# A change to a kernel

A Trainium2 kernel in raw Bass. Each change is traced through the code before it is run; then its result is given, and at the end why.

## The inputs

From the reference program:

~~~python
D_MODEL = 1024
BATCH = 1
SEQ = 512
DEPTH = 2
DEC_BATCH = 8
DEC_SEQ = 8
PAST_LEN = 2048
PAGE_SIZE = 128
N_A = DEPTH // 2
N_B = DEPTH - N_A
CONV_WIDTH = 31
D_FF = 4 * D_MODEL
PLE_DIM = 256
N_HEADS = 8
QK_NOPE = 128
QK_ROPE = 64
V_HEAD = 128
KV_LORA = 512
Q_LORA = 768
ROPE_THETA = 10000.0
Q_BLOCK = 128
EPS = 1e-6
SM_SCALE = (QK_NOPE + QK_ROPE) ** -0.5
kernel_name = 'yoco_conformer_mla_decoder_step'
_drawn_inputs = setup_inputs
def setup_inputs(seed: int = 0) -> dict:
    key = jax.random.key(seed)
    ks = iter(jax.random.split(key, 48))
    def nrm(shape, scale):
        return jax.random.normal(next(ks), shape, jnp.float32) * scale
    def gain(shape):
        return 1.0 + nrm(shape, 0.05)
    n_pages = PAST_LEN // PAGE_SIZE
    n_used = DEC_BATCH * n_pages
    n_phys = n_used + n_used // 4
    page_table = jax.random.permutation(next(ks), n_phys)[:n_used].reshape(DEC_BATCH, n_pages).astype(jnp.int32)
    return {
        'x_prompt': nrm((BATCH, SEQ, D_MODEL), 1.0),
        'x_sample': nrm((DEC_BATCH, DEC_SEQ, D_MODEL), 1.0),
        'state_conv': nrm((N_A, DEC_BATCH, CONV_WIDTH - 1, D_MODEL), 1.0),
        'cache_kv_latent': nrm((n_phys, PAGE_SIZE, KV_LORA), 1.0),
        'cache_k_rope': nrm((n_phys, PAGE_SIZE, QK_ROPE), 1.0),
        'page_table': page_table,
        'p_prompt': nrm((DEPTH, BATCH, SEQ, PLE_DIM), 1.0),
        'p_sample': nrm((DEPTH, DEC_BATCH, DEC_SEQ, PLE_DIM), 1.0),
        'norm_mix_pre': gain((DEPTH, D_MODEL)),
        'norm_mix_post': gain((DEPTH, D_MODEL)),
        'norm_ff_pre': gain((DEPTH, D_MODEL)),
        'norm_ff_post': gain((DEPTH, D_MODEL)),
        'conv_pw1': nrm((N_A, D_MODEL, 2 * D_MODEL), D_MODEL ** -0.5),
        'conv_dw': nrm((N_A, CONV_WIDTH, D_MODEL), CONV_WIDTH ** -0.5),
        'conv_dw_bias': nrm((N_A, D_MODEL), 0.01),
        'conv_ln_g': gain((N_A, D_MODEL)),
        'conv_ln_b': nrm((N_A, D_MODEL), 0.01),
        'conv_pw2': nrm((N_A, D_MODEL, D_MODEL), D_MODEL ** -0.5),
        'kv_in_norm': gain((D_MODEL,)),
        'w_dkv': nrm((D_MODEL, KV_LORA + QK_ROPE), D_MODEL ** -0.5),
        'kv_norm': gain((KV_LORA,)),
        'w_uk': nrm((KV_LORA, N_HEADS, QK_NOPE), KV_LORA ** -0.5),
        'w_uv': nrm((KV_LORA, N_HEADS, V_HEAD), KV_LORA ** -0.5),
        'w_dq': nrm((N_B, D_MODEL, Q_LORA), D_MODEL ** -0.5),
        'q_norm': gain((N_B, Q_LORA)),
        'w_uq': nrm((N_B, Q_LORA, N_HEADS * (QK_NOPE + QK_ROPE)), Q_LORA ** -0.5),
        'w_o': nrm((N_B, N_HEADS * V_HEAD, D_MODEL), (N_HEADS * V_HEAD) ** -0.5),
        'w_up': nrm((DEPTH, D_MODEL, D_FF), D_MODEL ** -0.5),
        'w_down': nrm((DEPTH, D_FF, D_MODEL), D_FF ** -0.5),
        'ple_proj': nrm((DEPTH, PLE_DIM, D_MODEL), PLE_DIM ** -0.5),
        'ple_gate': nrm((DEPTH, D_MODEL, D_MODEL), D_MODEL ** -0.5),
    }
def setup_inputs(seed=0):
    import zlib
    import numpy as np
    out = dict(_drawn_inputs(seed))
    spreads = {}
    factors = {'conv_dw_bias': 2.947, 'conv_ln_b': 6.042}
    for name, (base, spread) in spreads.items():
        noise = np.random.default_rng([zlib.crc32(name.encode()), seed]).standard_normal(out[name].shape)
        drawn = base * np.exp(spread * noise) if base else spread * noise
        out[name] = __import__('jax').numpy.asarray(drawn.astype(out[name].dtype))
    for name, factor in factors.items():
        out[name] = (out[name] * factor).astype(out[name].dtype)
    return out
~~~

## The kernel

This version passes the check below. Parts that the changes do not touch are left out, as marked.

~~~python
from contextlib import ExitStack
import numpy as np
import concourse.bass as bass
from concourse import mybir
F32 = mybir.dt.float32
F32R = mybir.dt.float32r
I32 = mybir.dt.int32
ACT = mybir.ActivationFunctionType
ALU = mybir.AluOpType
AX = mybir.AxisListType
P = 128
D = 1024
KT = D // P
TP, TS = 512, 64
T = TP + TS
# ... lines 16 to 22 stand in the diff
NCH = FF // P // FC
PLE = 256
NH, DN, DR, DV = 8, 128, 64, 128
CL, QL = 512, 768
PAGES, PAGE = 16, 128
# ... lines 28 to 31 left out
SLOT = 4 * (CL + DR)
# ... lines 33 to 41 left out
PHASES = [("pw1", 8, KT, 2, 2), ("pw2", 4, KT, 2, 1), ("mlp0", 4 * NCH, 0, 0, 1), ("ple0", 1, 2, 8, 1),
          ("gate0", 4, KT, 2, 1), ("dkv", 3, KT, 2, (1, 1, 2)), ("dq", 3, KT, 2, 1),
          ("uq", 6, QL // P, 2, (2, 2, 2, 2, 4, 4)), ("kvh", 4, CL // P, 0, 2), ("cache", 32, 0, 0, 8), ("uv", 2, CL // P, 0, 1), ("wo", 4, KT, 2, 1),
          ("mlp1", 4 * NCH, 0, 0, 1), ("ple1", 1, 2, 8, 1), ("gate1", 4, KT, 2, 1)]
RAW0, DENSE0, UNIT0, UNITS = {}, {}, {}, {}
PARTS, KIND = [], []
_d = _u = 0
for _n, _s, _k, _t, _parts in PHASES:
    RAW0[_n], DENSE0[_n], UNIT0[_n] = len(PARTS), _d, _u
# ... lines 51 to 56 left out
STATS = [("x0", KT), ("lm", KT), ("lv", KT), ("y0", KT), ("x1", KT), ("m0", KT), ("x2", KT), ("ck", CL // P),
         ("cq", QL // P), ("y1", KT), ("x3", KT), ("m1", KT)]
NT = dict(STATS)
PAIRS = [(h, 2 * j + t) for j in range(4) for h in range(2) for t in range(2)]
def tiles_of(s):
    if s in ("y0", "y1", "ck", "cq"):
        return PAIRS[:2 * NT[s]]
    if s in ("x1", "x3"):
        return [(h, m) for m in range(KT) for h in range(2)]
    return [(h, m) for h in range(2) for m in range(NT[s])]
SUMS = [("x0", 0), ("x0", 1), ("lm", 0), ("lm", 1), ("lv", 0), ("lv", 1), ("y0", 0), ("y0", 1), ("x1", 0), ("x1", 1),
        ("m0", 0), ("m0", 1), ("x2", 0), ("x2", 1), ("ck", 0), ("ck", 1), ("cq", 0), ("cq", 1),
        ("y1", 0), ("y1", 1), ("x3", 0), ("x3", 1), ("m1", 0), ("m1", 1)]
# ... lines 70 to 96 left out
UP = 8
CHUNK = 24
def unit_of(st, h, m):
    u0 = UNIT0[EVACUATED[st]]
    if st in ("m0", "m1"):
        return u0 + CHUNK * (NCH - 1) + UP + 8 * (m // 4) + 4 * h + m % 4
    return u0 + 4 * (m // 2) + 2 * h + m % 2
def freed(u):
    return BANKS + u + 1
def decoder_step(nc, io):
    with ExitStack() as ctx:
# ... lines 108 to 111 left out
        bank = [ctx.enter_context(nc.psum_tensor(f"bank{i}", [P, 512], F32)) for i in range(8)]
# ... lines 113 to 115 left out
        Y = sb("Y", [P, KT, T])
# ... lines 117 to 119 left out
        acc, sq = sb("acc", [P, 2, H]), sb("sq", [P, 2, H])
        scaled, prod = sb("scaled", [P, 2, H]), sb("prod", [P, 2, H])
        root = sb("root", [P, 2, H])
# ... lines 123 to 127 left out
        S = sb("S", [P, 8064])
# ... lines 129 to 137 left out
        QR = S[:, 0:2304].rearrange("p (j t) -> p j t", j=4)
# ... lines 139 to 150 left out
        ukT = acc[:, :, :].rearrange("p a b -> p (a b)")[:, 0:TP]
        PB = [prod[:, :, :].rearrange("p a b -> p (a b)")[:, 0:TP],
              scaled[:, :, :].rearrange("p a b -> p (a b)")[:, 0:TP]]
        flat = {n: t[:, :, :].rearrange("p a b -> p (a b)") for n, t in
# ... lines 155 to 159 left out
        unit_done, bank_free = sem("unit_done"), sem("bank_free")
# ... lines 161 to 170 left out
        def half(t, m, h):
            return t[:, m, h * H:(h + 1) * H]
# ... lines 173 to 181 left out
        sw_sig, sw_lin, sw_val = sem("sw_sig"), sem("sw_lin"), sem("sw_val")
# ... lines 183 to 186 left out
        rope_in, rot_done, rope_step = sem("rope_in"), sem("rot_done"), sem("rope_step")
        kv_turned, kv_staged, kv_out, cs_done = sem("kv_turned"), sem("kv_staged"), sem("kv_out"), sem("cs_done")
# ... lines 189 to 201 left out
        SLABS = {n: s for n, s, *_ in PHASES}
# ... lines 203 to 215 left out
        v_mm, v_used, uk_mm, uk_used, ql_mm, ql_used = (sem("v_mm"), sem("v_used"), sem("uk_mm"), sem("uk_used"),
                                                        sem("ql_mm"), sem("ql_used"))
# ... lines 218 to 227 left out
        dve_step, dup_set, seen, qsr_zero = sem("dve_step"), sem("dup_set"), sem("seen"), sem("qsr_zero")
        qrs_mm, qrs_c, uv_mm, y_turned, y_copied_v, y_copied_a = (sem("qrs_mm"), sem("qrs_c"), sem("uv_mm"),
# ... lines 230 to 232 left out
        def cache_loads(sp):
            g0 = RAW0["cache"]
            with sp.Fori(0, NS) as i:
# ... lines 236 to 238 left out
                for j in range(RING):
# ... lines 240 to 243 left out
                    if j == 0:
                        sp.wait_ge(lo_done, DENSE0["kvh"] + 4)
# ... lines 246 to 255 left out
        def _(sp):
# ... lines 257 to 263 left out
            def free(g, i=0):
# ... lines 265 to 270 left out
                sp.wait_ge(lo_done, DENSE0[kind] + j + 1)
# ... lines 272 to 307 left out
            sp.dma_start(x_stage[0:TS], io["x_sample"].rearrange("s t c -> (s t) c")).then_inc(x_in, 16)
# ... lines 309 to 329 left out
            for j in range(3):
# ... lines 331 to 336 left out
                else:
                    for c in range(2):
                        sp.dma_start(slot(g, 0, KT * P).rearrange("p (k n) -> p k n", k=KT)[:, :, 64 * c:64 * c + 64],
                                     wk[:, :, CL:CL + DR]).then_inc(landed[g % RING], 16)
# ... lines 341 to 343 left out
            uq = io["w_uq"][0].rearrange("(k p) (h e) -> p k h e", p=P, h=NH)
# ... lines 345 to 369 left out
            dense("wo", io["w_o"][0], KT, 256)
            sp.wait_ge(a_lo, A("o", 1, NH - 1))
# ... lines 372 to 375 left out
        STAGES, GATHER = ("sq", "acc"), ("R2", "root")
        scratch = flat["acc"]
        NK, NKR = scratch[:, 0:32].rearrange("p (c t) -> p c t", c=4), scratch[0:DR, 32:40]
        SN, PN = scratch[0:64, 64:72], scratch[0:64, 72:80]
        TOP, NM, ALPHA, PSUMS, SUMQ = (scratch[0:64, 80 + 8 * k:88 + 8 * k] for k in range(5))
        QS = flat["prod"][:, 0:256].rearrange("p (c q) -> p c q", c=4)
        QSR = flat["prod"][:, 256:384].rearrange("p (r q) -> p r q", r=2)
# ... lines 383 to 389 stand in the diff
        floats = {"ple0": 2048, "ple1": 2048, "uq": 1536}
        def slab_size(d):
            g, k, j = dense_slabs[d]
            return 1024 if (k, j) == ("dkv", 2) else floats.get(k, 2048)
# ... lines 394 to 401 left out
        def used_at(d):
# ... lines 403 to 411 left out
            return unit_done, UNIT0[kind] + UNITS[kind] // SLABS[kind] * (j + 1)
        @block.scalar
        def _(act):
            def hi(d, i=None, per=16):
                s, v = landed_at(d)
                act.wait_ge(s, v if i is None else v + per * i)
                if d >= WRING:
                    s, v = used_at(d - WRING)
                    act.wait_ge(s, v if i is None else v + (16 if KIND[dense_slabs[d][0]][0] == "pw1" or d == 8
                                                            else CHUNK) * i)
                elif i is not None:
                    act.wait_ge(bank_free, BANKS + 16 * i)
                nc.scalar.activation(WH[:, d % WRING, 0:slab_size(d)], raw_of(d), ACT.Copy).then_inc(hi_done, 1)
            def square(st, h, m, src):
                before = prev(SQ, (st, h, m), 2)
                if before:
                    act.wait_ge(acc_done, ACC(*before))
                nc.scalar.activation(sq[:, SQ(st, h, m) % 2, :], src, ACT.Square).then_inc(sq_done, 1)
            def root_of(st, h):
                if st in SCALED_BY_INPUT:
                    act.wait_ge(row_step, ROW(st, h))
                    src = root[:, h, :]
# ... lines 434 to 444 left out
            def split(v, h, m, src):
                if v in read_before:
                    act.wait_ge(unit_done, unit_end(read_before[v], h))
                if v in ("g0", "g1"):
                    act.wait_ge(unit_done, UNIT0["mlp" + v[1]] + CHUNK * NCH)
                g = gain_of[v]
                if g:
                    nc.scalar.activation(half(AH, m, h), src, ACT.Copy, scale=gain(g, m)).then_inc(a_hi, 1)
                else:
                    nc.scalar.activation(half(AH, m, h), src, ACT.Copy).then_inc(a_hi, 1)
# ... lines 455 to 462 left out
            for name, n in GAINS:
                act.dma_start(flat["prod"][row:row + n, 0:P], vec[name].rearrange("(r c) -> r c", c=P)).then_inc(vecs, 16)
# ... lines 465 to 469 left out
            def turned_input(e):
                act.wait_ge(turned, e + 1)
                src = bank[4 + e % 4]
                if e < 17:
                    nc.scalar.activation(X[:, e // 2, TP:T], src[:, 0:TS], ACT.Copy).then_inc(unturned_a, 1)
# ... lines 475 to 500 left out
            def gates(m):
                for h in range(2):
                    act.wait_ge(bank_free, freed(4 * m + 2 * h + 1))
                    nc.scalar.activation(prod[:, h, :], prod[:, h, :], ACT.Sigmoid).then_inc(gate_sig, 1)
            def products(m):
                act.wait_ge(v_done, 3 * m + 6)
                for n in range(CWP):
                    c, k = CWV + n, (CWP - 1) * m + n - 1
                    dst = flat[STAGES[k % 2]] if n else flat[GATHER[m % 2]]
# ... lines 510 to 515 left out
                    nc.scalar.activation(dst[:, TP:T].rearrange("p (s t) -> p s t", s=NS),
# ... lines 517 to 541 left out
            hi(2)
            for m in range(KT):
                if m < KT - 1:
                    gates(m + 1)
                    hi(m + 3)
# ... lines 547 to 552 left out
            give_state(KT - 1)
            for h in range(2):
                for m in range(KT):
                    act.wait_ge(centred, KT * h + m + 1)
# ... lines 557 to 579 stand in the diff
                    for m in range(KT):
                        act.wait_ge(x_done, XU(st, h, m))
                        split(v, h, m, half(X, m, h))
            def mlp(layer):
                phase, v = f"mlp{layer}", f"g{layer}"
                d0, u0, stx = DENSE0[phase], UNIT0[phase], f"x{2 * layer + 1}"
                b0 = UP * NCH * layer
                with act.Fori(0, NCH) as i:
                    for j in range(4):
                        hi(d0 + j + 1, i)
                        if j == 3:
                            for h in range(2):
                                act.wait_ge(acc_done, SQ(stx, h, 0) - 2 + 2 * i)
                                act.wait_ge(ones_set, 3)
                                nc.scalar.activation(sq[:, SQ(stx, h, 0) % 2, :],
# ... lines 595 to 598 left out
                        for k in range(5):
# ... lines 600 to 604 left out
                            if k:
                                n, q = n - 1, k - 1
                                act.wait_ge(bank_free, freed(u0 + n) + CHUNK * i)
                                nc.scalar.activation(half(BH, 2 * j + q % 2, q // 2), prod[:, n % 2, :], ACT.Copy)\
# ... lines 609 to 611 left out
                for e in range(4):
                    kt, part = e // 2, e % 2
                    a, b = (0, TP) if part == 0 else (TP, T)
# ... lines 615 to 617 left out
                for h in range(2):
                    for m in range(KT):
                        act.wait_ge(bank_free, freed(unit_of(st, h, m)))
                        square(st, h, m, half(Y, m, h))
                    root_of(st, h)
                for h in range(2):
                    for m in range(KT):
                        act.wait_ge(x_done, XU(st, h, m))
                        split(v, h, m, half(X, m, h))
                hi(DENSE0[f"ple{layer}"] + 1)
                d0, u0 = DENSE0[f"gate{layer}"], UNIT0[f"gate{layer}"]
                for j in range(4):
                    if d0 + j + 1 < len(dense_slabs):
                        hi(d0 + j + 1)
                    for k in range(4):
                        n = 4 * j + k
                        act.wait_ge(unit_done, u0 + n + 1)
                        if n >= 2:
# ... lines 636 to 643 stand in the diff
                    act.wait_ge(xg_done, XG(0, h, m))
                    split("kv", h, m, half(X, m, h))
                    square("x2", h, m, half(X, m, h))
            hi_steps("dkv")
            for h in range(2):
                root_of("x2", h)
            for h in range(2):
                for m in range(KT):
                    split("mx", h, m, half(X, m, h))
            hi(DENSE0["dq"] + 1)
            for h, m in tiles_of("ck"):
                act.wait_ge(bank_free, freed(unit_of("ck", h, m)))
                square("ck", h, m, half(CK, m, h))
            hi(DENSE0["dq"] + 2)
# ... lines 658 to 663 left out
            hi(DENSE0["dq"] + 3)
            for h, m in tiles_of("cq"):
                act.wait_ge(bank_free, freed(unit_of("cq", h, m)))
                square("cq", h, m, half(Y, m, h))
            for h in range(2):
                root_of("cq", h)
            for h in range(2):
                for m in range(6):
                    act.wait_ge(sc_done, SC("cq", h, m))
                    split("cq", h, m, scaled[:, SC("cq", h, m) % 2, :])
            for j in range(6):
                hi(DENSE0["uq"] + j + 1)
# ... lines 676 to 681 left out
                nc.scalar.activation(kv_stage[0:n, 0:CL], bank[4][0:n, 0:CL], ACT.Copy).then_inc(kv_staged, 1)
                nc.scalar.activation(kv_stage[0:n, CL:CL + DR], bank[5][0:n, 0:DR], ACT.Copy).then_inc(kv_staged, 1)
                act.wait_ge(kv_staged, 2 * j + 2)
                for a, b, prompt, sample in ((0, CL, "new_kv_prompt", "new_kv_sample"),
                                             (CL, CL + DR, "new_kr_prompt", "new_kr_sample")):
# ... lines 687 to 733 left out
            pt(NH - 1, 3)
            head_out(NH - 1)
            def key(c, n):
# ... lines 737 to 739 left out
                dst, src = (BH[:, c, 0:TP], bank[4 + c][:, 0:TP]) if c < 4 else (BH[:, :, TP:T], rope_bank)
                nc.scalar.activation(dst, src, ACT.Copy).then_inc(key_hi, 1)
            def queries(i):
                act.wait_ge(new_in, 5 + 5 * i)
                act.wait_ge(score_mm, 1 + 4 * i)
                nc.scalar.activation(AH[:, 0:4, TP:T], QS, ACT.Copy).then_inc(q_hi, 1)
                nc.scalar.activation(AH[:, 4:6, TP:T], QSR, ACT.Copy).then_inc(q_hi, 1)
            def new_values(i):
                act.wait_ge(new_nat, 2 + i)
                nc.scalar.activation(NEWC, bank[4][0:TQ, 0:CL], ACT.Copy).then_inc(new_nat_c, 1)
# ... lines 750 to 782 left out
            hi(DENSE0["uv"])
            nc.scalar.activation(BH[:, :, 0:TP], QLAT[:, :, :], ACT.Copy).then_inc(b_hi, 1)
            for hd in range(NH):
                if hd % 4 == 0:
# ... lines 787 to 794 stand in the diff
                if b >= 2:
                    act.wait_ge(y_out[b % 2], 16 * (b // 2))
                nc.scalar.activation(yflat[0:n, (b % 2) * D:(b % 2) * D + 512], bank[4 + 2 * (b % 2)][0:n, 0:512],
                                     ACT.Copy).then_inc(y_copied_a, 1)
# ... lines 799 to 808 left out
        def _(pool):
            def lo(d, i=None):
                pool.wait_ge(hi_done, d + 1 + (0 if i is None else RING * i))
                n = slab_size(d)
                nc.gpsimd.tensor_tensor(WL[:, d % WRING, 0:n], raw_of(d), WH[:, d % WRING, 0:n].bitcast(F32),
                                        ALU.subtract).then_inc(lo_done, 1)
            def add(st, h, m):
                pool.wait_ge(sq_done, SQ(st, h, m))
                src = sq[:, SQ(st, h, m) % 2, :]
                if m == 0:
                    before = [k for k in SUMS[:SUMS.index((st, h))] if k[1] == h]
                    if before:
                        pool.wait_ge(rstd_done, RSTD(*before[-1]))
                    nc.gpsimd.tensor_copy(acc[:, h, :], src).then_inc(acc_done, 1)
                else:
                    pool.wait_ge(acc_done, ACC(st, h, m - 1))
                    nc.gpsimd.tensor_tensor(acc[:, h, :], acc[:, h, :], src, ALU.add).then_inc(acc_done, 1)
# ... lines 826 to 836 left out
            for s, n in ((bank_free, BANKS), (v_done, 3), (u_lo, 2), (key_lo, 5), (score_mm, 1), (new_nat, 1),
                         (lat_out, 1)):
                pool.sem_inc(s, n)
            lo(0)
            for h in range(2):
                for m in range(KT):
                    add("x0", h, m)
            lo(1)
            def gated_rows(m):
                pool.wait_ge(gate_sig, 2 * m + 1)
                nc.gpsimd.tensor_tensor(V[:, m, CW - 1:CW - 1 + H], scaled[:, 0, :], prod[:, 0, :], ALU.mult)\
                    .then_inc(v_done, 1)
                pool.wait_ge(gate_sig, 2 * m + 2)
                nc.gpsimd.tensor_tensor(V[:, m, CW - 1 + H:VP], scaled[:, 1, 0:TP - H], prod[:, 1, 0:TP - H],
                                        ALU.mult).then_inc(v_done, 1)
                nc.gpsimd.tensor_tensor(
                    V[:, m, VP:VW].rearrange("p (s c) -> p s c", s=NS)[:, :, CW - 1:VSQ],
                    scaled[:, 1, TP - H:H].rearrange("p (s c) -> p s c", s=NS),
                    prod[:, 1, TP - H:H].rearrange("p (s c) -> p s c", s=NS), ALU.mult).then_inc(v_done, 1)
            gated_rows(0)
            lo(2)
            for m in range(KT):
                if m < KT - 1:
                    gated_rows(m + 1)
                    lo(m + 3)
                z = flat[GATHER[m % 2]]
                for n in range(1, CWP):
                    k = (CWP - 1) * m + n - 1
                    pool.wait_ge(prod_done, 2 * (CWP * m + n + 1))
                    if n > 1:
                        pool.wait_ge(z_step, k)
                    nc.gpsimd.tensor_tensor(z, z, flat[STAGES[k % 2]], ALU.add).then_inc(z_step, 1)
# ... lines 869 to 880 stand in the diff
                for h in range(2):
                    pool.wait_ge(sc_done, SC(st, h, KT - 1))
                    nc.gpsimd.memset(Y[:, :, h * H:(h + 1) * H], 0.0).then_inc(y_zero, 1)
                    nc.gpsimd.memset(acc[:, h, :], 0.0).then_inc(acc_zero, 1)
            def mlp(layer):
                phase = f"mlp{layer}"
                d0, b0, stx = DENSE0[phase], UP * NCH * layer, f"x{2 * layer + 1}"
                pool.wait_ge(acc_zero, 2 * layer + 2)
                with pool.Fori(0, NCH) as i:
                    for j in range(4):
                        lo(d0 + j + 1, i)
                        if j == 3:
                            for h in range(2):
                                pool.wait_ge(sq_done, SQ(stx, h, 0) + 2 * i)
                                pool.wait_ge(acc_done, SQ(stx, h, 0) - 2 + 2 * i)
                                nc.gpsimd.tensor_tensor(acc[:, h, :], acc[:, h, :], sq[:, SQ(stx, h, 0) % 2, :], ALU.add)\
                                    .then_inc(acc_done, 1)
                        if j < 2:
                            for k in range(4):
                                n, h, m = 4 * j + k, k // 2, 2 * j + k % 2
                                pool.wait_ge(u_hi, b0 + n + 1 + UP * i)
                                nc.gpsimd.tensor_tensor(half(BL, m, h), prod[:, n % 2, :], half(BH, m, h).bitcast(F32),
                                                        ALU.subtract).then_inc(u_lo, 1)
                st = f"m{layer}"
                for h in range(2):
                    for m in range(KT):
                        add(st, h, m)
                for h in range(2):
                    for m in range(KT):
                        scale(st, h, m, half(Y, m, h))
                lo(DENSE0[f"ple{layer}"] + 1)
# ... lines 912 to 919 stand in the diff
                    add("x2", h, m)
            lo_steps("dkv")
            lo(DENSE0["dq"] + 1)
            for h, m in tiles_of("ck"):
                add("ck", h, m)
            lo(DENSE0["dq"] + 2)
# ... lines 926 to 928 left out
            lo(DENSE0["dq"] + 3)
            for h, m in tiles_of("cq"):
                add("cq", h, m)
            for h in range(2):
                for m in range(6):
                    scale("cq", h, m, half(Y, m, h))
            pool.wait_ge(ck_val, 8)
            nc.gpsimd.tensor_copy(CS[:, :, :], CK[:, :, TP:T]).then_inc(cs_done, 1)
# ... lines 937 to 944 stand in the diff
            steps = [0]
            def link(ins):
                steps[0] += 1
                ins.then_inc(dve_step, 1)
                dve.wait_ge(dve_step, steps[0])
            def lo(v, h, m, src):
                dve.wait_ge(a_hi, A(v, h, m))
                g = gain_of[v]
                if g:
                    nc.vector.scalar_tensor_tensor(out=half(AL, m, h), in0=src, scalar=gain(g, m),
                                                   in1=half(AH, m, h).bitcast(F32), op0=ALU.mult, op1=ALU.subtract)\
                        .then_inc(a_lo, 1)
                else:
                    nc.vector.tensor_tensor(half(AL, m, h), src, half(AH, m, h).bitcast(F32), ALU.subtract)\
                        .then_inc(a_lo, 1)
            def row(st, h):
# ... lines 961 to 966 left out
                nc.vector.tensor_tensor(root[:, h, :], bank[4 + h][:, 0:H], R2[:, h, :], ALU.mult).then_inc(row_step, 1)
            def rstd(st, h):
                dve.wait_ge(root_done, ROOT(st, h))
                if st in SCALED_BY_INPUT:
                    link(nc.vector.reciprocal(root[:, h, :], root[:, h, :]))
                    f = acc[:, h, :] if st in ("m0", "m1") else R1[:, h, :]
                    nc.vector.tensor_tensor(R2[:, h, :], root[:, h, :], f, ALU.mult).then_inc(rstd_done, 1)
                else:
                    r = R1 if st[0] == "x" else R2
                    nc.vector.reciprocal(r[:, h, :], root[:, h, :]).then_inc(rstd_done, 1)
            def update(st, h, post, v):
                for m in range(KT + 1):
                    if m < KT:
                        dve.wait_ge(sc_done, SC(st, h, m))
                        nc.vector.scalar_tensor_tensor(out=half(X, m, h), in0=scaled[:, SC(st, h, m) % 2, :],
                                                       scalar=gain(post, m), in1=half(X, m, h), op0=ALU.mult,
                                                       op1=ALU.add).then_inc(x_done, 1)
                    if m:
                        lo(v, h, m - 1, half(X, m - 1, h))
            def evacuate(phase, dst, units, done=0):
                for n, (h, m) in list(enumerate(units))[done:]:
                    u = UNIT0[phase] + n
                    dve.wait_ge(unit_done, u + 1)
                    nc.vector.tensor_copy(dst(h, m), bank[u % BANKS][:, 0:H]).then_inc(bank_free, 1)
            pairs = PAIRS
# ... lines 992 to 1001 left out
            def scaled_rows(m, h):
                for t, buf in enumerate((scaled, prod)):
# ... lines 1004 to 1007 left out
                    nc.vector.tensor_tensor(buf[:, h, :], bank[n][:, 0:H], R1[:, h, :], ALU.mult).then_inc(bank_free, 1)
            def convolve(m, parity):
                vm, ym = V[:, bass.ds(m, 1), :], Y[:, bass.ds(m, 1), :]
# ... lines 1011 to 1013 left out
                for c in range(CWV):
                    for part in range(2):
                        if part == 0:
                            dst, src = ym[:, 0, 0:TP], vm[:, 0, c:c + TP]
                        else:
                            dst = ym[:, 0, TP:T].rearrange("p (s t) -> p s t", s=NS)
                            src = vm[:, 0, VP:VW].rearrange("p (s c) -> p s c", s=NS)[:, :, c:c + TQ]
                        w = wm[:, 0, c:c + 1]
                        if c == 0:
                            nc.vector.tensor_scalar(dst, src, w, gm, ALU.mult, ALU.add).then_inc(conv_step, 1)
                        else:
                            dve.wait_ge(conv_step, 2 * c + part - 1 + 2 * CWV * m)
                            nc.vector.scalar_tensor_tensor(out=dst, in0=src, scalar=w, in1=dst, op0=ALU.mult,
                                                           op1=ALU.add).then_inc(conv_step, 1)
                dve.wait_ge(z_step, CWP - 1 + (CWP - 1) * m)
                dve.wait_ge(conv_step, 2 * CWV + 2 * CWV * m)
                nc.vector.tensor_tensor(ym[:, 0, :], ym[:, 0, :], flat[GATHER[parity]], ALU.add).then_inc(tile_done, 1)
# ... lines 1031 to 1033 left out
            for m in range(KT):
                lo("x0", 0, m, half(X, m, 0))
            dve.wait_ge(unturned_a, 8)
            for m in range(KT):
                lo("x0", 1, m, half(X, m, 1))
# ... lines 1039 to 1057 left out
                nc.vector.tensor_scalar(R2[:, h, :], bank[4 + h][:, 0:H], 1.0 / D, None, ALU.mult).then_inc(rstd_done, 1)
            for h in range(2):
                dve.wait_ge(rstd_done, RSTD("lm", h))
                for m in range(KT):
                    nc.vector.tensor_tensor(half(Y, m, h), half(Y, m, h), R2[:, h, :], ALU.subtract).then_inc(centred, 1)
# ... lines 1063 to 1068 stand in the diff
                        dve.wait_ge(sw_sig, n + 1)
                        nc.vector.tensor_scalar(scaled[:, k, :], scaled[:, k, :], gain("ln_g", m), gain("ln_b", m),
                                                ALU.mult, ALU.add).then_inc(sw_lin, 1)
                        dve.wait_ge(sw_lin, n + 1)
                        nc.vector.tensor_tensor(prod[:, n % 2, :], prod[:, n % 2, :], scaled[:, k, :], ALU.mult)\
                            .then_inc(sw_val, 1)
                    if m:
                        lo("sw", h, m - 1, prod[:, (n if m == KT else n - 1) % 2, :])
            def after_mixer(phase, st, post, v, stx):
                evacuate(phase, lambda h, m: half(Y, m, h), pairs)
                for h in range(2):
                    rstd(st, h)
                    update(st, h, post, v)
            def mlp(layer):
                phase, v = f"mlp{layer}", f"g{layer}"
                u0, b0 = UNIT0[phase], UP * NCH * layer
                dve.wait_ge(y_zero, 2 * layer + 2)
                with dve.Fori(0, NCH) as i:
                    for n in range(UP):
                        dve.wait_ge(relu_done, b0 + n + 1 + UP * i)
                        dve.wait_ge(u_lo, b0 + n + 1 + UP * i)
                        nc.vector.tensor_tensor(prod[:, n % 2, :], scaled[:, n % 2, :], bank[(u0 + n) % BANKS][:, 0:H],
                                                ALU.mult).then_inc(bank_free, 1)
                    for n in range(UP, CHUNK):
# ... lines 1093 to 1095 left out
                        nc.vector.tensor_tensor(half(Y, m, h), half(Y, m, h), bank[(u0 + n) % BANKS][:, 0:H], ALU.add)\
                            .then_inc(bank_free, 1)
                for h in range(2):
                    rstd(f"x{2 * layer + 1}", h)
                for e in range(4):
                    kt, part = e // 2, e % 2
                    a, b = (0, TP) if part == 0 else (TP, T)
# ... lines 1103 to 1111 left out
                for h in range(2):
                    update(st, h, f"ff_post{layer}", v)
                    for m in range(KT):
                        u = up + 8 * h + m
                        dve.wait_ge(unit_done, u + 1)
                        nc.vector.tensor_copy(half(Y, m, h), bank[u % BANKS][:, 0:H]).then_inc(bank_free, 1)
                ug = UNIT0[f"gate{layer}"]
                for n, (h, m) in enumerate(GATE_ORDER):
                    u = ug + n
                    dve.wait_ge(sig_done, 16 * layer + n + 1)
                    nc.vector.tensor_tensor(scaled[:, n % 2, :], prod[:, n % 2, :], half(Y, m, h), ALU.mult)\
                        .then_inc(bank_free, 1)
                    dve.wait_ge(bank_free, freed(u))
# ... lines 1125 to 1137 left out
            dve.wait_ge(bank_free, freed(UNIT0["dkv"] + 9))
            link(nc.vector.tensor_tensor(KR, KR, r1, ALU.mult))
            for h in range(2):
                for m in range(KT):
                    lo("mx", h, m, half(X, m, h))
            evacuate("dq", lambda h, m: half(Y, m, h), pairs[:4])
# ... lines 1144 to 1147 left out
            evacuate("dq", lambda h, m: half(Y, m, h), pairs[:8], 4)
# ... lines 1149 to 1158 left out
            evacuate("dq", lambda h, m: half(Y, m, h), pairs[:12], 8)
# ... lines 1160 to 1163 left out
            for h in range(2):
                for m in range(6):
                    lo("cq", h, m, scaled[:, SC("cq", h, m) % 2, :])
            def rotate(n, t):
                dve.wait_ge(rot_done, n + 1)
                for b, c0, c1 in ((6, 0, TP), (7, TP, T)):
                    nc.vector.tensor_tensor(flat["prod"][:, c0:c1], bank[b][:, 0:c1 - c0], SIN[:, c0:c1], ALU.mult)\
                        .then_inc(rope_step, 1)
                nc.vector.tensor_tensor(t, t, COS, ALU.mult).then_inc(rope_step, 1)
                dve.wait_ge(rope_step, 4 * n + 3)
                nc.vector.tensor_tensor(t, t, flat["prod"][:, 0:T], ALU.add).then_inc(rope_step, 1)
                dve.wait_ge(rope_step, 4 * n + 4)
            dve.wait_ge(rope_in, 16)
            rotate(0, KR)
            for n, (h, m) in enumerate(pairs + pairs[:8]):
                u = UNIT0["uq"] + n
                dve.wait_ge(unit_done, u + 1)
                dst = half(Y, m, h) if n < 16 else half(QR, m, h)
                nc.vector.tensor_copy(dst, bank[u % BANKS][:, 0:H]).then_inc(bank_free, 1)
            dve.wait_ge(bank_free, freed(UNIT0["uq"] + 23))
            for j in range(4):
                rotate(1 + j, QR[:, j, :])
# ... lines 1186 to 1191 stand in the diff
            dve.wait_ge(consts, 48)
            dve.wait_ge(kv_out, 32 * 5)
            def head_values(hd):
                dve.wait_ge(v_mm, hd // 2 + 1)
                if hd:
                    dve.wait_ge(pv_mm, hd)
                for q in range(2):
                    nc.vector.tensor_copy(vn[:, 256 * q:256 * q + 256].rearrange("p (k v) -> p k v", k=2),
                                          bank[1 + q][:, 0:512].rearrange("p (k e v) -> p k e v", k=2, e=2)[:, :, hd % 2])\
# ... lines 1201 to 1208 stand in the diff
                nc.vector.tensor_copy(QLAT.rearrange("p c (s h t) -> p c s h t", s=NS, h=NH)[:, :, :, hd, :],
                                      bank[3][:, 0:256].rearrange("p (c s t) -> p c s t", c=4, s=NS))\
                    .then_inc(ql_used, 1)
            def top(hd, qb):
# ... lines 1213 to 1215 left out
                nc.vector.tensor_tensor(b[:, qb * P:(qb + 1) * P], b[:, qb * P:(qb + 1) * P], cmask, ALU.add)\
# ... lines 1217 to 1227 left out
                w = (qb + 1) * P
                nc.vector.tensor_scalar(PB[n % 2][:, 0:w], PB[n % 2][:, 0:w], tiny[:, c + 3:c + 4], None,
                                        ALU.mult).then_inc(p_ready, 1)
            def head_out(hd):
# ... lines 1232 to 1238 stand in the diff
                head_values(hd)
                top(hd, 1)
                norm(hd, 0)
                norm(hd, 1)
                top(hd, 2)
                if hd < NH - 1:
                    head_uk(hd + 1)
# ... lines 1246 to 1249 left out
                if hd < NH - 1:
                    head_latent(hd + 1)
                norm(hd, 3)
            head_out(NH - 1)
            dve.wait_ge(cs_done, 1)
            dve.wait_ge(ql_used, NH)
# ... lines 1256 to 1263 left out
            def queries(i):
                dve.wait_ge(q_hi, 2 + 2 * i)
                nc.vector.tensor_tensor(AL[:, 0:4, TP:T], QS, AH[:, 0:4, TP:T].bitcast(F32), ALU.subtract)\
                    .then_inc(q_lo, 1)
                nc.vector.tensor_tensor(AL[:, 4:6, TP:T], QSR, AH[:, 4:6, TP:T].bitcast(F32), ALU.subtract)\
                    .then_inc(q_lo, 1)
            def key(c, n):
                dve.wait_ge(key_hi, c + 1 + 5 * n)
                dst, part, src = (BL[:, c, 0:TP], BH[:, c, 0:TP], bank[4 + c][:, 0:TP]) if c < 4 else \
                    (BL[:, :, TP:T], BH[:, :, TP:T], rope_bank)
# ... lines 1274 to 1276 left out
            def new_top(i):
                dve.wait_ge(new_mm, 1 + i)
                step(nc.vector.tensor_tensor(SN, bank[3][0:64, 256:264], nmask, ALU.add))
# ... lines 1280 to 1308 left out
            def gain_output(j, i):
# ... lines 1310 to 1312 left out
                else:
                    dve.wait_ge(out_done, j + OUTS * i)
                    nc.vector.scalar_tensor_tensor(out=OUT, in0=OUT, scalar=col(ALPHA, j), in1=bank[2][0:64, :],
                                                   op0=ALU.mult, op1=ALU.add).then_inc(out_done, 1)
# ... lines 1317 to 1360 left out
        def _(pe):
# ... lines 1362 to 1371 left out
            def unit(u, d, kt, n, c, h, src, ready=None, i=None, per_iter=0, last_of_slab=False):
                b = bank[u % BANKS][:, 0:H]
                pe.wait_ge(bank_free, u + 1 if i is None else u + 1 + per_iter * i)
# ... lines 1375 to 1391 left out
            def product(phase, kt, n, tiles, v, src=None, after=()):
                u = UNIT0[phase]
                for j in range(SLABS[phase]):
# ... lines 1395 to 1398 left out
                    for h in range(2):
                        for t in range(nt):
# ... lines 1401 to 1404 left out
                            pe.wait_ge(bank_free, u + 1)
# ... lines 1406 to 1427 left out
                    ins = nc.tensor.transpose(dst[:, 0:NG], flat["prod"][0:NG, 0:P], ident[0:NG, 0:NG])
# ... lines 1429 to 1446 left out
            def pw1_units(m, parity, h):
                pe.wait_ge(lo_done, 1 + m)
                for t in range(2):
                    u = 2 * h + t
                    pe.wait_ge(bank_free, u + 1 + 4 * m)
# ... lines 1452 to 1505 left out
            def mlp(layer):
                phase = f"mlp{layer}"
                d0, u0, b0 = DENSE0[phase], UNIT0[phase], UP * NCH * layer
                with pe.Fori(0, NCH) as i:
                    n = 0
                    for j in range(4):
                        slab_ready(d0 + j, i)
                        for h in range(2):
                            for t in range(2 if j < 2 else 4):
                                pe.wait_ge(bank_free, u0 + n + 1 + CHUNK * i)
# ... lines 1516 to 1532 left out
                for e in range(4):
# ... lines 1534 to 1540 left out
                    else:
                        ins = nc.tensor.transpose(bank[7][:, 0:TS], p_stage[0:TS, 4, kt * P:(kt + 1) * P],
                                                  ident[0:TS, 0:TS])
# ... lines 1544 to 1556 left out
            def rot(n, t):
                if n:
                    pe.wait_ge(rope_step, 4 * n)
                nc.tensor.matmul(bank[6][:, 0:TP], ROT, t[:, 0:TP], start=True, stop=True)
                nc.tensor.matmul(bank[7][:, 0:TS], ROT, t[:, TP:T], start=True, stop=True).then_inc(rot_done, 1)
            pe.wait_ge(rope_in, 16)
            pe.wait_ge(dve_step, KR_STEP)
            rot(0, KR)
            u = UNIT0["uq"]
            for j in range(6):
                d = DENSE0["uq"] + j
                slab_ready(d)
                for h in range(2):
                    for t in range(2):
                        pe.wait_ge(bank_free, u + 1)
# ... lines 1572 to 1578 left out
                if j < 5:
                    t0, n = tokens[j]
                    pe.wait_ge(rope_step, 4)
                    pe.wait_ge(rstd_done, RSTD("cq", 1))
                    if j:
                        pe.wait_ge(kv_staged, 2 * j)
                    for c in range(4):
                        nc.tensor.transpose(bank[4][0:n, c * P:(c + 1) * P], CK[:, c, t0:t0 + n], ident[:, :])
# ... lines 1587 to 1603 stand in the diff
                w = head_slab(hd)[0]
                slab_ready(DENSE0["kvh"] + hd // 2)
                if hd:
                    pe.wait_ge(kvt_used, hd)
# ... lines 1608 to 1612 left out
            def pair_values(hd, q):
                w = head_slab(hd)[0]
                if hd and q == 0:
                    pe.wait_ge(v_used, 2 * hd)
                for kb in (2 * q, 2 * q + 1):
                    for k in range(4):
                        a = 1024 + k * 256
                        ins = three(bank[1 + q][:, (kb % 2) * 256:(kb % 2) * 256 + 256],
                                    (BH[:, k, kb * P:(kb + 1) * P], BL[:, k, kb * P:(kb + 1) * P]),
                                    (WH[:, w, a:a + 256], WL[:, w, a:a + 256]), k == 0, k == 3, None)
                if q == 1:
                    ins.then_inc(v_mm, 1)
            def head_uk(hd):
                raw = head_slab(hd)[1]
                if hd:
                    pe.wait_ge(ql_used, hd)
                for k in range(4):
                    a = k * 256 + hd % 2 * P
                    ins = nc.tensor.transpose(bank[3][:, k * P:(k + 1) * P], raw[:, a:a + P], ident[:, :])
                ins.then_inc(uk_mm, 1)
            def head_latent(hd):
                pe.wait_ge(uk_used, hd + 1)
                if hd % 2:
                    pe.sem_inc(pe_read_raw, 1)
                for c in range(4):
                    ins = nc.tensor.matmul(bank[3][:, c * TS:(c + 1) * TS], ukT[:, c * P:(c + 1) * P], Y[:, hd, TP:T],
                                           start=True, stop=True)
                ins.then_inc(ql_mm, 1)
            def head_scores(hd, qb):
# ... lines 1642 to 1649 left out
                nc.tensor.matmul(dst, Y[:, hd, q], kT[:, 0:w], start=True, stop=False)
                nc.tensor.matmul(dst, QR[r0:r0 + DR, hd // 2, q], KR[r0:r0 + DR, 0:w], start=False, stop=True)\
# ... lines 1652 to 1661 left out
            def head_out(hd):
                pe.wait_ge(pt_used, 4 * hd + 4)
                pe.wait_ge(v_used, 2 * hd + 2)
                if hd:
                    pe.wait_ge(a_lo, A("o", 0, hd - 1))
                for k in range(4):
# ... lines 1668 to 1678 stand in the diff
                if hd:
                    head_turn(hd - 1, 3)
                head_scores(hd, 1)
                if hd:
# ... lines 1683 to 1687 left out
                if more:
                    head_uk(hd + 1)
                head_turn(hd, 1)
                if pair:
                    pair_values(hd + 1, 0)
# ... lines 1693 to 1695 left out
                if pair:
                    pair_values(hd + 1, 1)
                head_turn(hd, 2)
            head_turn(NH - 1, 3)
            head_out(NH - 1)
            pe.wait_ge(a_lo, A("o", 0, NH - 1))
            pe.wait_ge(ql_used, NH)
            g0 = RAW0["cache"]
            def page_slab(j, c):
                src = RAW[:, (g0 + j) % RING]
                if c < 4:
                    for q in range(4):
                        ins = nc.tensor.transpose(bank[4 + c][:, q * P:(q + 1) * P],
                                                  src[:, q * CL + c * P:q * CL + (c + 1) * P], ident[:, :])
                else:
                    for q in range(2):
                        a = 4 * CL + q * P
# ... lines 1713 to 1812 left out
            pe.wait_ge(a_lo, A("o", 1, NH - 1))
# ... lines 1814 to 1833 left out
def shape_constants():
# ... lines 1835 to 1839 left out
    hd = DR // 2
# ... lines 1841 to 1843 left out
    c[:, 320:320 + T] = np.tile(np.cos(ang), (P // hd, 1))
    c[:, 896:896 + T] = np.tile(np.sin(ang), (P // hd, 1))
# ... lines 1846 to 1866 left out
~~~

## The check

Each version is built for the chip and then run in the instruction-level simulator with its race detector on. The run must end, and the outputs must be finite and agree with the reference within bounds. A version can fail by a data race, a semaphore race, a deadlock, NaN or inf, wrong values, a read of memory that it has not written, or a refusal by the build. The simulator fills memory that was never written with NaN and refuses most reads of bytes that still belong to an earlier tile.

## Change 1, to the kernel above

~~~diff
--- before.py
+++ after.py
@@ -16,7 +16,7 @@
 H = T // 2
 NS, TQ = 8, 8
 CW = 31
-CWV = 21
+CWV = 20
 CWP = CW - CWV
 FF = 4 * D
 FC = 4
@@ -383,7 +383,7 @@
         NEWC, NPT = flat["sq"][0:TQ, 0:CL], flat["root"][0:TQ, 0:64]
         SP = flat["scaled"][0:64, 0:512]
         rope_bank = bank[3][:, 0:256].rearrange("p (a b) -> p a b", a=4)
-        DUP = flat["sq"][:, 0:256].rearrange("p (e c) -> p e c", e=2)
+        DUP = flat["root"][:, 0:256].rearrange("p (e c) -> p e c", e=2)
         def col(t, j):
             return t[:, j:j + 1]
         dense_slabs = [(g, k, j) for g, (k, j) in enumerate(KIND) if k != "cache"]
@@ -557,23 +557,29 @@
                     square("lv", h, m, half(Y, m, h))
             for h in range(2):
                 root_of("lv", h)
-            for h in range(2):
-                for m in range(KT):
-                    n = KT * h + m
+            for n in range(2 * KT + 1):
+                if n < 2 * KT:
+                    h, m = divmod(n, KT)
                     act.wait_ge(sc_done, SC("sw", h, m))
                     if n >= 2:
                         act.wait_ge(a_lo, A("x0", 1, KT - 1) + n - 1)
                     nc.scalar.activation(prod[:, n % 2, :], scaled[:, SC("sw", h, m) % 2, :], ACT.Sigmoid,
                                          bias=gain("ln_b", m), scale=gain("ln_g", m)).then_inc(sw_sig, 1)
-                    act.wait_ge(sw_val, n + 1)
-                    split("sw", h, m, prod[:, n % 2, :])
-            def hi_steps(phase, done=0):
-                for j in range(done, SLABS[phase]):
+                if n:
+                    h, m = divmod(n - 1, KT)
+                    act.wait_ge(sw_val, n)
+                    split("sw", h, m, prod[:, (n - 1) % 2, :])
+            def hi_steps(phase):
+                for j in range(SLABS[phase]):
                     hi(DENSE0[phase] + j + 1)
-            def after_mixer(st, v):
-                for h, m in PAIRS:
-                    act.wait_ge(bank_free, freed(unit_of(st, h, m)))
-                    square(st, h, m, half(Y, m, h))
+            def after_mixer(phase, st, v, done=0):
+                for j in range(5):
+                    if done <= j < 4:
+                        hi(DENSE0[phase] + j + 1)
+                    if j:
+                        for h, m in PAIRS[4 * j - 4:4 * j]:
+                            act.wait_ge(bank_free, freed(unit_of(st, h, m)))
+                            square(st, h, m, half(Y, m, h))
                 for h in range(2):
                     root_of(st, h)
                 for h in range(2):
@@ -636,8 +642,7 @@
                             act.wait_ge(bank_free, freed(u0 + n - 2))
                         nc.scalar.activation(prod[:, n % 2, :], bank[(u0 + n) % BANKS][:, 0:H], ACT.Sigmoid)\
                             .then_inc(sig_done, 1)
-            hi_steps("pw2", 1)
-            after_mixer("y0", "ff0")
+            after_mixer("pw2", "y0", "ff0", 1)
             mlp(0)
             for h in range(2):
                 for m in range(KT):
@@ -787,8 +792,7 @@
                     hi(DENSE0["uv"] + hd // 4 + 1)
                 act.wait_ge(uv_mm, hd + 1)
                 nc.scalar.activation(AH[:, hd, TP:T], bank[hd % 4][:, 0:TS], ACT.Copy).then_inc(a_hi, 1)
-            hi_steps("wo")
-            after_mixer("y1", "ff1")
+            after_mixer("wo", "y1", "ff1")
             mlp(1)
             for b, (t0, n) in enumerate(tokens):
                 act.wait_ge(y_turned, 2 * b + 1)
@@ -869,12 +873,16 @@
             for h in range(2):
                 for m in range(KT):
                     scale("sw", h, m, half(Y, m, h))
-            def lo_steps(phase, done=0):
-                for j in range(done, SLABS[phase]):
+            def lo_steps(phase):
+                for j in range(SLABS[phase]):
                     lo(DENSE0[phase] + j + 1)
-            def after_mixer(st, stx):
-                for h, m in PAIRS:
-                    add(st, h, m)
+            def after_mixer(phase, st, done=0):
+                for j in range(5):
+                    if done <= j < 4:
+                        lo(DENSE0[phase] + j + 1)
+                    if j:
+                        for h, m in PAIRS[4 * j - 4:4 * j]:
+                            add(st, h, m)
                 for h in range(2):
                     for m in range(KT):
                         scale(st, h, m, half(Y, m, h))
@@ -912,8 +920,7 @@
                 for j in range(4):
                     if DENSE0[f"gate{layer}"] + j + 1 < len(dense_slabs):
                         lo(DENSE0[f"gate{layer}"] + j + 1)
-            lo_steps("pw2", 1)
-            after_mixer("y0", "x1")
+            after_mixer("pw2", "y0", 1)
             mlp(0)
             for h in range(2):
                 for m in range(KT):
@@ -937,8 +944,7 @@
             lo_steps("uq")
             lo_steps("kvh")
             lo_steps("uv")
-            lo_steps("wo")
-            after_mixer("y1", "x3")
+            after_mixer("wo", "y1")
             mlp(1)
         @block.vector
         def _(dve):
@@ -1063,6 +1069,7 @@
             dve.wait_ge(centred, 16)
             for h in range(2):
                 rstd("lv", h)
+            for h in range(2):
                 for m in range(KT + 1):
                     if m < KT:
                         n, k = KT * h + m, SC("sw", h, m) % 2
@@ -1186,6 +1193,8 @@
             for e in range(2):
                 for r in range(2):
                     nc.vector.tensor_copy(DUP[:, e, DR * r:DR * r + DR], ident[:, DR * e:DR * e + DR]).then_inc(dup_set, 1)
+            dve.wait_ge(uk_mm, 1)
+            nc.vector.tensor_copy(ukT, bank[3][:, 0:CL]).then_inc(uk_used, 1)
             dve.wait_ge(qrs_mm, 1)
             nc.vector.tensor_copy(QRS.rearrange("p (s h t) -> p h s t", s=NS, h=NH),
                                   bank[5][:, 0:512].rearrange("p (h s t) -> p h s t", s=NS, h=NH)).then_inc(qrs_c, 1)
@@ -1201,8 +1210,7 @@
                         .then_inc(v_used, 1)
             def head_uk(hd):
                 dve.wait_ge(uk_mm, hd + 1)
-                if hd:
-                    dve.wait_ge(ql_mm, hd)
+                dve.wait_ge(ql_mm, hd)
                 nc.vector.tensor_copy(ukT, bank[3][:, 0:CL]).then_inc(uk_used, 1)
             def head_latent(hd):
                 dve.wait_ge(ql_mm, hd + 1)
@@ -1232,7 +1240,6 @@
                 dve.wait_ge(a_hi, A("o", 0, hd))
                 nc.vector.tensor_tensor(AL[:, hd, 0:TP], bank[7][:, 0:TP], AH[:, hd, 0:TP].bitcast(F32), ALU.subtract)\
                     .then_inc(a_lo, 1)
-            head_uk(0)
             head_latent(0)
             for hd in range(NH):
                 top(hd, 0)
@@ -1587,17 +1594,6 @@
                     nc.tensor.transpose(bank[5][0:n, 0:DR], KR[0:DR, t0:t0 + n], ident[0:DR, 0:DR])\
                         .then_inc(kv_turned, 1)
             pe.wait_ge(bank_free, freed(u - 1))
-            for j in range(4):
-                rot(1 + j, QR[:, j, :])
-            pe.wait_ge(rope_step, 20)
-            pe.wait_ge(kv_staged, 10)
-            pe.wait_ge(dup_set, 4)
-            for h in range(NH):
-                e = h % 2
-                ins = nc.tensor.matmul(bank[5][:, h * TS:(h + 1) * TS], DUP[:, e, :],
-                                       QR[:, h // 2, TP:T], start=True, stop=True)
-            ins.then_inc(qrs_mm, 1)
-            pe.wait_ge(qrs_c, 1)
             def head_slab(hd):
                 return (DENSE0["kvh"] + hd // 2) % WRING, RAW[:, (RAW0["kvh"] + hd // 2) % RING]
             def head_keys(hd):
@@ -1668,11 +1664,24 @@
                     ins = nc.tensor.matmul(bank[7][:, k * P:TP], vn[:, k * P:(k + 1) * P], PT[:, k, k * P:TP],
                                            start=k == 0, stop=k == 3)
                 ins.then_inc(pv_mm, 1)
+            rot(1, QR[:, 0, :])
             head_keys(0)
+            rot(2, QR[:, 1, :])
             head_uk(0)
-            for q in range(2):
-                pair_values(0, q)
+            pair_values(0, 0)
+            rot(3, QR[:, 2, :])
+            pair_values(0, 1)
+            rot(4, QR[:, 3, :])
+            pe.wait_ge(rope_step, 20)
+            pe.wait_ge(kv_staged, 10)
+            pe.wait_ge(dup_set, 4)
+            for h in range(NH):
+                e = h % 2
+                ins = nc.tensor.matmul(bank[5][:, h * TS:(h + 1) * TS], DUP[:, e, :],
+                                       QR[:, h // 2, TP:T], start=True, stop=True)
+            ins.then_inc(qrs_mm, 1)
             head_latent(0)
+            pe.wait_ge(qrs_c, 1)
             for hd in range(NH):
                 more, pair = hd < NH - 1, hd % 2 == 1 and hd < NH - 1
                 head_scores(hd, 0)
~~~

### Trace

1. The diff, in order.
- `CWV` 21 to 20, so `CWP` 10 to 11: tap split, `conv_step`, `z_step`, `prod_done`.
- `DUP` moves from `flat["sq"]` to `flat["root"]`, columns 0:256.
- ACT: the swish loop becomes 17 trips, with `split` one tile behind the sigmoid; `hi` steps are interleaved with squares in `after_mixer`.
- Pool: `lo` steps are interleaved with `add` in the same pattern.
- DVE: both `rstd("lv", h)` come before the swish loop.
- DVE: the first `ukT` copy (acc, bank 3) precedes `qrs_mm`; `head_uk(0)` and the `if hd` go.
- PE: rotations (banks 6, 7) interleave with head 0's keys, uk and values; the DUP product (bank 5) follows, then `head_latent(0)`, then the wait on `qrs_c`.

2. Taps. DVE does c = 0..19, two parts each, so `conv_step` gains 40 per m. Its wait is `2 * c + part - 1 + 2 * CWV * m`. For m=0, c=1, part=0 that is 1; for m=7, c=19, part=1 it is 38+280 = 318, the same part's c=18 step. The closing wait is 40+40m.
Pool adds n = 1..10, k = 10m+n-1, and `z_step` reaches 10 per m, matching `CWP - 1 + (CWP - 1) * m`. The product wait is `2 * (11m + n + 1)`: 4 at the first add, 176 at m=7, n=10, which is 8*11 products in two parts. ACT's taps are `CWV + n` = 20..30, so 31 in all. Stage buffers use `k % 2` on both engines, and k stays consecutive across m (9 to 10). ACT's reuse waits in 510 to 515 are left out; the printed formulas carry the constant by name.

3. Can the delayed split hang the swish? ACT: sig0; sig1, split0; sig2, split1. sig2 waits for `a_lo` base+1, which is lo0. DVE: val0; val1, lo0; val2, lo1. lo0 needs split0, and split0 needs `sw_val` 1 from val0. Since sig1 is already issued, DVE's val1 runs and lo0 follows.
At the half boundary ACT does sig8, split7, then sig9 waiting for base+8 = lo7. DVE at h=0, m=8 does lo7 after split7, then val8 after sig8. At the end n=16 issues only split15 after `sw_val` 16, and DVE ends with lo15. No cycle.

4. Does sig(n+1) clobber the tile that split n reads? Sigmoid n+1 writes `prod[:, (n+1) % 2]`, and split n reads `prod[:, n % 2]`. Sigmoid n+2 returns to that slot with `a_lo` at base+n+1, so lo n is done; lo n itself waited for `a_hi` of split n. Both readers are ordered before the overwrite.

5. `rstd("lv", 1)` writes `R2[:, 1, :]`. The previous readers are the centring subtractions, and `dve.wait_ge(centred, 16)` stands above. ACT issues `root_of("lv", 0)` and `root_of("lv", 1)` before any sigmoid, so the earlier wait cannot depend on the swish. The increment order of `rstd_done` remains h=0 then h=1.

6. Interleaved mixer, pw2 with done=1. j=0 does nothing; j=1 is hi(d0+2) then squares 0..3; j=2 hi(d0+3), squares 4..7; j=3 hi(d0+4), squares 8..11; j=4 squares 12..15. The hi set equals the old `range(1, 4)`. For wo, j=0..3 equals the old four.
Squares 0..3 need the evacuation of slab 0's four units, which DVE performs without ACT. Slab d0+1 was prepared earlier. Slab d0+2 is prepared before squares 0..3, so PE is never waiting for a conversion behind squares of its own slab. Pool runs lo, then four adds; square n waits for the add of n-2, and Pool reaches those adds after a lo whose hi is already issued. Per half, PAIRS gives m = 0,1 then 2,3, so `ACC(st, h, m - 1)` is earlier. m=0 waits for the previous `rstd_done`. This closes.

7. Attention start. PE still waits for `freed(u - 1)`, the last of 24 uq units, so banks 0..3 and QR are evacuated.
PE: rot1, keys, rot2, uk, values q=0, rot3, values q=1, rot4, waits of 20/10/4, DUP product, latent, `qrs_c`. DVE: rotate 1..4, four DUP copies, `uk_mm` 1, ukT copy, `qrs_mm`, QRS copy. Rot4 waits for `rope_step` 16 from rotate(3); rotate(4) brings 20. uk is issued before the DUP wait, so DVE passes `uk_mm`. Latent waits for `uk_used` 1, incremented before DVE blocks on anything from the DUP product. ACT's kv staging needs `kv_turned`, issued in the uq loop. No cycle shows. The kvh slab comes from ACT and Pool steps that were already queued.

8. PSUM collisions? The Trainium skill's page "PSUM — Partial Sum Buffer" says two engines may not touch one bank and quadrant at once. Rotations use 6 and 7, read by DVE before the next `rope_step` multiple of 4. Values use 1 and 2, uk 3, DUP 5 after `kv_staged` 10. Bank 3 passes PE, DVE (`uk_mm`), PE (`uk_used`), DVE (`ql_mm`). Scores cannot begin before `qrs_c`. The bank of `head_keys` is in 1608 to 1612, left out; nothing printed places it on 5, 6 or 7.

9. SBUF aliases. DUP in root: the last writer and reader is the cq rstd. DVE waited for `root_done`, and its own reciprocals feed `rstd_done`, on which later work hangs. DUP occupies 256 of 576 columns. Does anything overwrite root before the DUP product? The first printed later user is NPT, in the cache phase after `qrs_c`. The move out of sq is consistent with keys of head 0 now being copied earlier, though kT's address is left out.
ukT in acc: earlier contents fed the cq sums, whose root DVE has waited for. Head 1's copy waits for `ql_mm` 1, after PE has read ukT for head 0.
Moving this copy ahead of `dve.wait_ge(kv_out, 32 * 5)` removes that protection. Would `kv_stage` lie in acc or root? Its declaration is left out, so the printed lines cannot show an overlap.

10. BH/BL for `head_keys(0)` and `pair_values(0, ...)`: previously these also came after `rope_step` 20 and `qrs_c`. PE has still waited for `rope_step` 4, the cq rstd and `kv_staged` 8 in the uq loop, which lie after the ck work in DVE's and ACT's code. The exact split lines are left out. The weights are guarded by `slab_ready`.

11. Weighing: counts and cycles close everywhere that is printed. The riskiest new access is the early DVE write of `ukT` into acc, ordered against old readers by `root_done` and against PE by `uk_used` and `ql_mm`, with only the unseen placement of `kv_stage` leaving doubt. The forecast is a pass; a data race through an unseen alias is the next possibility.

Verdict before the run: it passes the check (chance of passing: 73 in 100).

### Result

The version passed the check.

## Why change 1 passed

A near version deadlocked:

~~~text
DeadlockException: Deadlock detected!
simulate(): machine quiescent with 52 timeline(s) still parked — deadlock:
  core 0 I-1222: parked on SemWait { wait: SyncWait { sync_type: semaphore, id: 125, ant_name: Some("sc_done"), wait_mode: sem_ge_imm, wait_value: Some(9), wait_reg: None }, receive_overhead_ns: 4 }
  core 0 I-126: parked on SemWait { wait: SyncWait { sync_type: semaphore, id: 105, ant_name: Some("lo_done"), wait_mode: sem_ge_reg, wait_value: None, wait_reg: Some("SP_tmp_123") }, receive_overhead_ns: 0 }
[cut]
~~~

From that version to this one:

~~~diff
--- before.py
+++ after.py
@@ -1070,4 +1070,5 @@
             for h in range(2):
                 rstd("lv", h)
+            for h in range(2):
                 for m in range(KT + 1):
                     if m < KT:
~~~

The tight place is the half boundary of the swish. ACT now runs `split` one tile late, so split 7 is issued only after sigmoid 8, which waits `sc_done` for `SC("sw", 1, 0)`. That is 9: "sw" is the first set scaled, eight tiles in half 0, then this one. Pool's scale of that tile needs the half-1 `lv` statistic from DVE's `rstd("lv", 1)` (the wait inside `scale` is left out, so this link is inferred).

In the near version `rstd("lv", h)` and the tile loop shared one `for h`. DVE's half 0 ended with `lo("sw", 0, 7, ...)`, which waits `a_hi` from split 7, before it reached `rstd("lv", 1)`. The circle is sigmoid 8, scale, `rstd`, lo 7, split 7, sigmoid 8. The message fits: I-1222 is parked on `sc_done` at 9. The `lo_done` wait is likely downstream.

The second `for h in range(2):` puts both `rstd` calls ahead of the loop. They need only `root_done`, and ACT issues both `root_of("lv", h)` before any sigmoid. The deciding rule comes from the code: each engine's stream blocks in order, so a producer must stand before any wait that depends on it.

On a chip. No chip run of this version is shown, and a pass in the simulator leaves that open.

The trace in hindsight. The forecast was right. Step 3 walked sigmoid, val, split and lo across the half boundary, and step 5 noted that both `rstd` calls stand before the loop and depend only on ACT's earlier `root_of`. Together they hold the needed facts, but step 3 never asked what feeds `sc_done` 9, so the need for the hoist was not named, and step 11 ranked `ukT` in `acc` as the riskiest access.

Step 2's stage reuse waits, step 8's bank for `head_keys`, step 9's `kv_stage` and kT addresses and step 10's split lines rested on left-out code. The result settles these for the simulator only.

To carry over. When one engine's consumer step is delayed by a tile in a loop over halves, follow the first tile of the next half back through its scale and statistic, and check that no engine must finish the last delayed tile before producing that statistic.
